# A change to a kernel

A Trainium2 kernel in Tile. Each change is traced through the code before it is run; then its result is given, and at the end why.

## The inputs

From the reference program:

~~~python
D_MODEL = 1024
BATCH = 1
SEQ = 256
DEPTH = 2
N_HEADS = 16
HEAD_DIM = D_MODEL // N_HEADS
ROPE_DIM = HEAD_DIM // 4
ROPE_THETA = 500000.0
ATTN_SCALE = HEAD_DIM ** -0.5
DILATED_PAIRS = ((128, 1), (512, 4), (2048, 16))
N_DIL = len(DILATED_PAIRS)
BAND_BLOCK = 128
MOBA_BLOCK = 256
MOBA_TOPK = 3
MOBA_QCHUNK = 128
D_FF = 2816
CONV_WIDTH = 3
RMS_EPS = 1e-6
N_LAYERS_A = (DEPTH + 1) // 2
N_LAYERS_B = DEPTH // 2
kernel_name = "hybrid_dilated_moba_convffn"
_drawn_inputs = setup_inputs
def setup_inputs(seed: int = 0) -> dict:
    key = jax.random.key(seed)
    ks = jax.random.split(key, 16)
    hd_all = N_HEADS * HEAD_DIM
    def w(k, shape, fan_in):
        return jax.random.normal(k, shape, jnp.float32) * fan_in ** -0.5
    def gain(k, shape):
        return 1.0 + 0.1 * jax.random.normal(k, shape, jnp.float32)
    return {
        'x': jax.random.normal(ks[0], (BATCH, SEQ, D_MODEL), jnp.float32),
        'attn_norm': gain(ks[1], (DEPTH, D_MODEL)),
        'a_w_qkv': w(ks[2], (N_LAYERS_A, D_MODEL, 3 * N_DIL * hd_all), D_MODEL),
        'a_q_norm': gain(ks[3], (N_LAYERS_A, N_DIL, HEAD_DIM)),
        'a_k_norm': gain(ks[4], (N_LAYERS_A, N_DIL, HEAD_DIM)),
        'a_w_o': w(ks[5], (N_LAYERS_A, hd_all, D_MODEL), hd_all),
        'b_w_qkv': w(ks[6], (N_LAYERS_B, D_MODEL, 3 * hd_all), D_MODEL),
        'b_q_norm': gain(ks[7], (N_LAYERS_B, HEAD_DIM)),
        'b_k_norm': gain(ks[8], (N_LAYERS_B, HEAD_DIM)),
        'b_w_o': w(ks[9], (N_LAYERS_B, hd_all, D_MODEL), hd_all),
        'ffn_norm': gain(ks[10], (DEPTH, D_MODEL)),
        'ffn_w_up': w(ks[11], (DEPTH, D_MODEL, 2 * D_FF), D_MODEL),
        'ffn_conv_w': w(ks[12], (DEPTH, CONV_WIDTH, 2 * D_FF), CONV_WIDTH),
        'ffn_conv_b': 0.01 * jax.random.normal(ks[13], (DEPTH, 2 * D_FF), jnp.float32),
        'ffn_w_down': w(ks[14], (DEPTH, D_FF, D_MODEL), D_FF),
    }
def setup_inputs(seed=0):
    import zlib
    import numpy as np
    out = dict(_drawn_inputs(seed))
    spreads = {}
    factors = {'a_q_norm': 2.836,
     'a_k_norm': 2.823,
     'b_q_norm': 3.488,
     'b_k_norm': 3.897,
     'ffn_conv_b': 5.261}
    for name, (base, spread) in spreads.items():
        noise = np.random.default_rng([zlib.crc32(name.encode()), seed]).standard_normal(out[name].shape)
        drawn = base * np.exp(spread * noise) if base else spread * noise
        out[name] = __import__('jax').numpy.asarray(drawn.astype(out[name].dtype))
    for name, factor in factors.items():
        out[name] = (out[name] * factor).astype(out[name].dtype)
    return out
~~~

## The kernel

This version passes the check below.

~~~python
from contextlib import ExitStack
import numpy as np
import concourse.bass as bass
import concourse.tile as tile
from concourse import mybir
from concourse.masks import make_identity
from concourse._compat import with_exitstack
F32 = mybir.dt.float32
F32R = mybir.dt.float32r
I32 = mybir.dt.int32
AF = mybir.ActivationFunctionType
ALU = mybir.AluOpType
AX = mybir.AxisListType
P = 128
D = 1024
S = 256
NH = 16
HD = 64
NG = 3
DFF = 2816
NFB = DFF // P
PK = 8 + 128 + 128 + 2 * 8 * NFB
EPS = 1e-6
HS = 4
SW = HS * HD
NSEC = NH // HS
NEG = -1.0e30
PAIRS = ((128, 1), (512, 4), (2048, 16))
RAW, WB, QB, TB, AHEAD = 4, 8, 5, 6, 5
def r32(ap):
    return ap.bitcast(F32)
class Stream:
    def __init__(self, nc, pool, srcs):
        self.nc, self.pool, self.srcs = nc, pool, srcs
        self.raw, self.parts = [], []
        self.taken = self.free = self.done = 0
        self.gone = set()
    def load(self, n=RAW):
        while len(self.raw) < min(len(self.srcs), self.done + n):
            src = self.srcs[len(self.raw)]
            t = self.pool.tile(list(src.shape), F32, name="raw", bufs=RAW)
            if len(src.shape) > 3 and src.shape[2] > 1:
                for i in range(src.shape[1]):
                    self.nc.sync.dma_start(t[:, i], src[:, i])
            else:
                self.nc.sync.dma_start(t, src)
            self.raw.append(t)
    def start(self, n=1):
        for _ in range(n):
            if len(self.parts) < min(len(self.srcs), self.free + WB):
                raw = self.raw[len(self.parts)]
                hi = self.pool.tile(list(raw.shape), F32R, name="whi", bufs=WB)
                lo = self.pool.tile(list(raw.shape), F32R, name="wlo", bufs=WB)
                self.nc.scalar.activation(hi, raw, AF.Copy)
                self.parts.append((hi, lo))
    def finish(self):
        while self.done < len(self.parts):
            hi, lo = self.parts[self.done]
            self.nc.vector.tensor_sub(lo, self.raw[self.done], r32(hi))
            self.done += 1
            self.load()
    def pump(self, n=1):
        self.start(n)
        self.finish()
    def take(self, n):
        while len(self.parts) < self.taken + n:
            k = len(self.parts)
            self.pump()
            assert len(self.parts) > k
        self.taken += n
        return [(i, *self.parts[i]) for i in range(self.taken - n, self.taken)]
    def release(self, *units):
        self.gone.update(u[0] for u in units)
        while self.free in self.gone:
            self.free += 1
@with_exitstack
def trunk_kernel(ctx, tc, x, attn_norm, a_w_qkv, a_w_o, b_w_qkv, b_w_o, ffn_norm, ffn_w_up, ffn_w_down,
                 pack, mask_a, mask_b, out):
    nc = tc.nc
    cp = ctx.enter_context(tc.tile_pool(name="cp", bufs=1))
    wp = ctx.enter_context(tc.tile_pool(name="wp", bufs=1))
    bp = ctx.enter_context(tc.tile_pool(name="bp", bufs=1))
    sp = ctx.enter_context(tc.tile_pool(name="sp", bufs=1))
    ps = ctx.enter_context(tc.tile_pool(name="ps", bufs=1, space=bass.MemoryType.PSUM))
    ctx.enter_context(tc.manual_schedule())
    def qkv_cols(w, k0, nk, c0, n, stride):
        row = w.shape[1]
        return bass.AP(tensor=w.tensor, offset=w.offset + k0 * P * row + c0,
                       ap=[[row, P], [P * row, nk], [stride, n], [1, SW]])
    def qkv_units(w, ng):
        h3 = ng * NH * HD
        for sec in range(NSEC):
            for g in range(ng):
                c0 = g * NH * HD + sec * SW
                yield from (qkv_cols(w, 2 * u, 2, c0, 2, h3) for u in range(4))
            c0 = 2 * h3 + sec * SW
            if ng == 3:
                yield from (qkv_cols(w, 2 * u, 2, c0, 2, NH * HD) for u in range(4))
                c0 += 2 * NH * HD
            yield from (qkv_cols(w, 4 * u, 4, c0, 1, SW) for u in range(2))
    OUT_UNITS = (((0, 0), (0, 1), (1, 0), (1, 1), (0, 2), (1, 2), (0, 3), (1, 3)),
                 ((0, 0), (1, 0), (0, 1), (1, 1), (0, 2), (1, 2), (0, 3), (1, 3)))
    def out_units(l, w):
        wv = w.rearrange("(k p) n -> p k n", p=P)
        for n, u in OUT_UNITS[l]:
            yield wv[:, 2 * u:2 * u + 2, n * 512:(n + 1) * 512]
    NPAIR = NFB // 2
    NT = 3
    def ffn_units(l):
        wu = ffn_w_up[l].rearrange("(k p) n -> p k n", p=P)
        wd = ffn_w_down[l].rearrange("(b p) n -> p b n", p=P)
        for f in range(NPAIR):
            d = 0 < f <= NPAIR - NT
            for j in range(2):
                c0 = j * DFF + f * 2 * P
                yield from (wu[:, 4 * h:4 * h + 4, c0:c0 + 2 * P] for h in range(2))
            if d:
                yield from (wd[:, 2 * (f - 1) + j, :] for j in range(2))
        for b in range(NFB - 2 * NT, NFB):
            yield wd[:, b, :]
    ws = Stream(nc, wp, [u for l, (q, ng, o) in enumerate(((a_w_qkv[0], NG, a_w_o[0]), (b_w_qkv[0], 1, b_w_o[0])))
                         for it in (qkv_units(q, ng), out_units(l, o), ffn_units(l)) for u in it])
    now = [0]
    first, pre, post = {}, {}, {}
    def at(table, dt, fn, *args):
        table.setdefault(now[0] + dt, []).append((fn, args))
    def turn(fn, pump=True):
        t = now[0]
        if pump:
            ws.start(1 if len(ws.parts) - ws.taken >= AHEAD else 2)
        for f, a in first.pop(t, ()):
            f(*a)
        ws.finish()
        for f, a in pre.pop(t, ()):
            f(*a)
        if fn is not None:
            fn()
        for f, a in post.pop(t, ()):
            f(*a)
        now[0] += 1
    xr = cp.tile([P, 2, D], F32, name="xr")
    def gain_row(eng, src, l):
        g = cp.tile([P, D], F32, name="gain", bufs=1)
        eng.dma_start(g, src[l:l + 1, :].to_broadcast([P, D]))
        return g
    def load_classes(c):
        for a in range(2):
            nc.sync.dma_start(xr[a * 64:(a + 1) * 64, c, :],
                              x[0].rearrange("(i a c) d -> a c i d", a=2, c=2)[a, c])
    load_classes(0)
    gain = gain_row(nc.sync, attn_norm, 0)
    ident = cp.tile([P, P], F32, name="ident")
    make_identity(nc, ident)
    ws.load(2)
    load_classes(1)
    ws.load()
    pk = cp.tile([P, PK], F32, name="pk")
    nc.gpsimd.dma_start(pk, pack)
    mA = cp.tile([P, 768], F32, name="mA")
    nc.gpsimd.dma_start(mA, mask_a)
    mB = cp.tile([P, 384], F32, name="mB")
    nc.gpsimd.dma_start(mB, mask_b)
    gcol = pk[:, 0:8].rearrange("p (j g) -> p j g", j=2)
    tabs = [pk[:, 8 + 64 * l:72 + 64 * l].rearrange("p (c j d) -> p c j d", c=2, j=2) for l in range(2)]
    gbf = pk[:, 136:264].rearrange("p (m d) -> p m d", d=16)
    cwT = [pk[:, 264 + l * 176:440 + l * 176] for l in range(2)]
    CG = cp.tile([P, 2, 4, 2, 16], F32, name="CG")
    SG = cp.tile([P, 2, 4, 2, 16], F32, name="SG")
    for tab, m0, m1 in ((tabs[0], 0, 6), (tabs[1], 6, 8)):
        for c in range(2):
            n = m1 - m0
            g = gbf[:, m0:m1]
            o = CG[:, c].rearrange("p g j d -> p (g j) d")[:, m0:m1]
            nc.gpsimd.tensor_mul(o, tab[:, c, 0:1, :].to_broadcast([P, n, 16]), g)
            o = SG[:, c].rearrange("p g j d -> p (g j) d")[:, m0:m1]
            nc.gpsimd.tensor_mul(o[:, :, 0:8], tab[:, c, 1:2, 0:8].to_broadcast([P, n, 8]), g[:, :, 8:16])
            nc.gpsimd.tensor_mul(o[:, :, 8:16], tab[:, c, 1:2, 8:16].to_broadcast([P, n, 8]), g[:, :, 0:8])
    gqk = cp.tile([P, 4], F32, name="gqk")
    nc.gpsimd.tensor_mul(gqk, gcol[:, 0, :], gcol[:, 1, :])
    nc.gpsimd.memset(gqk[0:16, :], 1.0)
    nc.gpsimd.memset(gqk[64:80, :], 1.0)
    MAGIC = 1597463007.0
    def rsqrt_heads(ssq, scale):
        e = nc.gpsimd
        shape = [P, 2 * HS]
        v = sp.tile(shape, F32, name="rs_v", bufs=2)
        e.tensor_scalar(v, ssq, scale, EPS, op0=ALU.mult, op1=ALU.add)
        yi = sp.tile(shape, I32, name="rs_y", bufs=2)
        e.tensor_scalar(yi, v.bitcast(I32), -0.5, MAGIC, op0=ALU.mult, op1=ALU.add)
        y = yi.bitcast(F32)
        for cubic in (True, False):
            t = sp.tile(shape, F32, name="rs_t", bufs=2)
            s = sp.tile(shape, F32, name="rs_s", bufs=2)
            y2 = sp.tile(shape, F32, name="rs_y2", bufs=2)
            e.tensor_mul(t, y, y)
            e.tensor_mul(t, t, v)
            if cubic:
                e.tensor_scalar(s, t, 0.375, -1.25, op0=ALU.mult, op1=ALU.add)
                e.tensor_mul(s, s, t)
                e.tensor_scalar(s, s, 1.875, None, op0=ALU.add)
            else:
                e.tensor_scalar(s, t, -0.5, 1.5, op0=ALU.mult, op1=ALU.add)
            e.tensor_mul(y2, s, y)
            y = y2
        return y
    def rsqrt_rows(acc, scale):
        w = sp.tile([P, 4], F32, name="rn_v", bufs=2)
        nc.vector.tensor_scalar(w[:, 0:1], acc[:, 0:1], 64 * scale, 64 * EPS, op0=ALU.mult, op1=ALU.add)
        nc.vector.scalar_tensor_tensor(w[:, 1:2], acc[:, 1:2], 64 * scale, w[:, 0:1], op0=ALU.mult, op1=ALU.add)
        yi = sp.tile([P, 1], I32, name="rn_i", bufs=2)
        nc.vector.tensor_scalar(yi, w[:, 1:2].bitcast(I32), -0.5, MAGIC - 2.0 ** 31, op0=ALU.mult, op1=ALU.add)
        nc.vector.tensor_scalar_mul(w[:, 2:3], w[:, 1:2], 0.25)
        nc.vector.tensor_scalar_mul(w[:, 3:4], w[:, 1:2], 0.0625)
        y = yi.bitcast(F32)
        for i in range(3):
            t = sp.tile([P, 1], F32, name="rn_t", bufs=2)
            nc.vector.scalar_tensor_tensor(t, y, w[:, i + 1:i + 2], y, op0=ALU.mult, op1=ALU.mult)
            y2 = sp.tile([P, 1], F32, name="rn_y", bufs=2)
            nc.vector.scalar_tensor_tensor(y2, t, -3.0, y, op0=ALU.add, op1=ALU.mult)
            y = y2
        return y
    class Norm:
        def __init__(self, dst, c, gain):
            self.dst, self.c, self.gain = dst, c, gain
            self.acc = sp.tile([P, 2], F32, name="nacc", bufs=2)
        def square(self, h):
            junk = sp.tile([P, 512], F32, name="sq", bufs=2)
            nc.scalar.activation(junk, xr[:, self.c, h * 512:(h + 1) * 512], AF.Square,
                                 accum_out=self.acc[:, h:h + 1])
        def scale(self):
            r = rsqrt_rows(self.acc, 1.0 / D)
            self.xn = []
            for h in range(2):
                xn = bp.tile([P, 512], F32, name="qk", bufs=4)
                sl = slice(h * 512, (h + 1) * 512)
                nc.vector.scalar_tensor_tensor(xn, xr[:, self.c, sl], r, self.gain[:, sl], op0=ALU.mult, op1=ALU.mult)
                self.xn.append(xn)
        def transpose(self, h):
            t = ps.tile([P, 512], F32, name="acc", bufs=3)
            for k in range(4):
                nc.tensor.transpose(t[:, k * P:(k + 1) * P], self.xn[h][:, k * P:(k + 1) * P], ident)
            split_T(self.dst, h * 4, 4, self.c, t)
        def finish(self):
            self.scale()
            for h in range(2):
                self.transpose(h)
    def split_T(dst, k0, nk, c, src_ps, spread=False):
        if spread:
            d = dst[:, k0:k0 + nk].rearrange("p k j (i a c) -> p j c k a i", a=2, c=2)[:, :, c]
            hi, lo = d[:, 0], d[:, 1]
            s = src_ps[:, 0:nk * P].rearrange("p (k a i) -> p k a i", a=2, i=64)
        else:
            cs = slice(c * P, (c + 1) * P)
            hi, lo = dst[:, k0:k0 + nk, 0, cs], dst[:, k0:k0 + nk, 1, cs]
            s = src_ps[:, 0:nk * P].rearrange("p (k t) -> p k t", t=P)
        nc.scalar.activation(hi, s, AF.Copy)
        nc.vector.tensor_sub(lo, s, r32(hi))
    def new_T():
        return cp.tile([P, 8, 2, S], F32R, name="xT", bufs=2)
    def new_acc():
        return ps.tile([P, 512], F32, name="acc", bufs=3)
    def mm3(acc, T, k, c, hi, lo, first, last):
        cs = slice(c * P, (c + 1) * P)
        nc.tensor.matmul(acc, T[:, k, 0, cs], hi, start=first, stop=False)
        nc.tensor.matmul(acc, T[:, k, 1, cs], hi, start=False, stop=False)
        nc.tensor.matmul(acc, T[:, k, 0, cs], lo, start=False, stop=last)
    def attention(xT, ng, g0, mask, chunk1):
        dil = ng == 3
        moff = 3 * P if dil else P
        aT = new_T()
        def product(n, done):
            nk = 4 // n
            nu = 8 // nk
            box = {}
            def part(c, u):
                def go():
                    if c == 0:
                        box[u] = ws.take(2)
                    if u == 0:
                        box["acc"] = new_acc()
                    for i, (_, hi, lo) in enumerate(box[u]):
                        for kk in range(nk):
                            k = (u + i) * nk + kk
                            mm3(box["acc"][:, 0:n * SW], xT, k, c, hi[:, kk].rearrange("p j n -> p (j n)"),
                                lo[:, kk].rearrange("p j n -> p (j n)"), k == 0, k == 7)
                    if c == 1:
                        ws.release(*box[u])
                    if u + 2 == nu:
                        done(c, box["acc"])
                return go
            for c in range(2):
                for u in range(0, nu, 2):
                    yield part(c, u)
        def qk_block(g, res):
            res.append(None)
            def done(c, acc):
                qk = bp.tile([P, 512], F32, name="qk", bufs=4)
                nc.scalar.activation(qk, acc, AF.Copy)
                sq = sp.tile([P, 512], F32, name="sq", bufs=2)
                nc.scalar.activation(sq, acc, AF.Square)
                at(first, 1, head_sums, c, qk, sq)
            def head_sums(c, qk, sq):
                ssq = sp.tile([P, 8], F32, name="qssq", bufs=2)
                nc.vector.tensor_reduce(ssq, sq.rearrange("p (h d) -> p h d", d=HD), axis=AX.X, op=ALU.add)
                at(pre, 1, rotate, c, qk, rsqrt_heads(ssq, 1.0 / HD))
            def rotate(c, qk, rs):
                t3 = qk.rearrange("p (h d) -> p h d", d=HD)
                nc.vector.tensor_mul(t3, t3, rs[:, :, None].to_broadcast([P, 8, HD]))
                t4 = qk.rearrange("p (j h d) -> p j h d", j=2, d=HD)
                ra = sp.tile([P, 2, HS, 16], F32, name="ra", bufs=1)
                rb = sp.tile([P, 2, HS, 16], F32, name="rb", bufs=1)
                cg = CG[:, c, g0 + g]
                sg = SG[:, c, g0 + g]
                nc.vector.tensor_mul(ra, t4[:, :, :, 0:16], cg[:, :, None, :].to_broadcast([P, 2, HS, 16]))
                for lo_, hi_ in ((0, 8), (8, 0)):
                    nc.vector.tensor_mul(rb[:, :, :, lo_:lo_ + 8], t4[:, :, :, hi_:hi_ + 8],
                                         sg[:, :, None, lo_:lo_ + 8].to_broadcast([P, 2, HS, 8]))
                nc.vector.tensor_add(t4[:, :, :, 0:16], ra, rb)
                at(post, 1, transpose, c, qk)
            def transpose(c, qk):
                if c == 0:
                    if dil and g > 0:
                        res[g] = [bp.tile([P, 2, 2, P], F32R, name="t0", bufs=TB) for _ in range(2)]
                    elif dil:
                        res[g] = [bp.tile([P, 2, 2, S], F32R, name="kT", bufs=QB) for _ in range(2)]
                    else:
                        res[g] = (bp.tile([P, 2, 2, P], F32R, name="t0", bufs=TB),
                                  bp.tile([P, 2, 2, P], F32R, name="t0", bufs=TB),
                                  bp.tile([P, 2, 2, S], F32R, name="kT", bufs=QB))
                tp = new_acc()
                for i in range(4):
                    nc.tensor.transpose(tp[:, i * P:(i + 1) * P], qk[:, i * P:(i + 1) * P], ident)
                q = tp[:, 0:2 * P].rearrange("p (r t) -> p r t", r=2)
                k = tp[:, 2 * P:4 * P].rearrange("p (r t) -> p r t", r=2)
                gk = gqk[:, g0 + g:g0 + g + 1]
                cs = slice(c * P, (c + 1) * P)
                def plain(t0):
                    nc.scalar.activation(r32(t0[:, 0]), q, AF.Copy)
                    nc.scalar.activation(r32(t0[:, 1]), k, AF.Copy, scale=gk)
                def split_q(hi, lo):
                    nc.scalar.activation(hi, q, AF.Copy)
                    nc.vector.tensor_sub(lo, q, r32(hi))
                def split_k(hi, lo):
                    nc.scalar.activation(hi, k, AF.Copy, scale=gk)
                    nc.vector.scalar_tensor_tensor(lo, k, gk, r32(hi), op0=ALU.mult, op1=ALU.subtract)
                if dil and g > 0:
                    plain(res[g][c])
                elif dil:
                    qT, kT = res[g]
                    split_k(kT[:, :, 0, cs], kT[:, :, 1, cs])
                    split_q(qT[:, :, 0, cs], qT[:, :, 1, cs])
                else:
                    t0, q1, kT = res[g]
                    split_k(kT[:, :, 0, cs], kT[:, :, 1, cs])
                    if c == 0:
                        plain(t0)
                    else:
                        split_q(q1[:, 0], q1[:, 1])
            yield from product(2, done)
        def v_block(n, res):
            def done(c, acc):
                if n == 2 or not dil:
                    res[c] = [bp.tile([P, SW], F32, name="v1", bufs=4)]
                    nc.scalar.activation(res[c][0], acc[:, 0:SW], AF.Copy)
                if n == 2:
                    t = bp.tile([P, 2, SW], F32, name="v2", bufs=3)
                    res[c].append(t)
                    for a in range(2):
                        r = slice(a * 64, (a + 1) * 64)
                        nc.scalar.activation(t[r, a], acc[r, SW:2 * SW], AF.Copy)
                elif dil:
                    t = res[c][1]
                    for a in range(2):
                        nc.scalar.activation(t[64 - a * 64:128 - a * 64, a], acc[a * 64:(a + 1) * 64, 0:SW], AF.Copy)
            yield from product(n, done)
        O, den = {}, {}
        def step_A(sec, c, heads, qkT, v):
            S2 = [ps.tile([P, 512], F32, name="S", bufs=2) for _ in range(2)]
            n = 3 * P if dil else (c + 1) * P
            cs = slice(c * P, (c + 1) * P)
            parts = ((0, 0), (1, 0), (0, 1))
            for i in range(0, len(heads), 2):
                two = [(S2[h % 2], i // 2 * n, slice(h % 2 * HD, h % 2 * HD + HD), h // 2) for h in heads[i:i + 2]]
                if not dil and c == 0:
                    t0 = qkT[0][0]
                    for s2, o, rows, pr in two:
                        nc.tensor.matmul(s2[:, o:o + n], r32(t0[rows, 0, pr]), r32(t0[rows, 1, pr]),
                                         start=True, stop=True)
                    continue
                for a, b in parts:
                    for s2, o, rows, pr in two:
                        q = qkT[0][0][rows, pr, a, cs] if dil else qkT[0][1][rows, a, pr]
                        k = qkT[0][-1][rows, pr, b]
                        nc.tensor.matmul(s2[:, o:o + S], q, k, start=(a + b == 0), stop=(b == 1))
                if dil:
                    for a in range(2):
                        r = slice(a * 64, (a + 1) * 64)
                        for j in range(2):
                            t = qkT[1 + (a + j) % 2][c]
                            for s2, o, rows, pr in two:
                                oj = o + S + j * 64
                                nc.tensor.matmul(s2[r, oj:oj + 64], r32(t[rows, 0, pr, r]), r32(t[rows, 1, pr, r]),
                                                 start=True, stop=True)
            at(first, 1, step_E, sec, c, heads, v, S2, n)
        def step_E(sec, c, heads, v, S2, n):
            if heads[0] == 0:
                den[sec, c] = sp.tile([P, HS], F32, name="den", bufs=4)
            sm = bp.tile([P, 768], F32, name="sm", bufs=2)
            mx = sp.tile([P, 4], F32, name="mx", bufs=2)
            nb_ = sp.tile([P, 4], F32, name="nbias", bufs=2)
            for i, h in enumerate(heads):
                sl = slice(i * n, (i + 1) * n)
                o = i // 2 * n
                nc.vector.tensor_tensor_reduce(
                    out=sm[:, sl], in0=S2[h % 2][:, o:o + n], in1=mask[:, c * moff:c * moff + n], op0=ALU.add,
                    op1=ALU.max, scale=1.0, scalar=-3.0e38, accum_out=mx[:, i:i + 1])
                nc.vector.tensor_scalar_mul(nb_[:, i:i + 1], mx[:, i:i + 1], -(HD ** -0.5))
                nc.scalar.activation(sm[:, sl], sm[:, sl], AF.Exp, bias=nb_[:, i:i + 1], scale=HD ** -0.5,
                                     accum_out=den[sec, c][:, h:h + 1])
            at(post, 1, step_T, sec, c, heads, v, sm, n)
        def step_T(sec, c, heads, v, sm, n):
            tot = n * len(heads)
            Tp = [ps.tile([P, 512], F32, name="PT", bufs=2) for _ in range((tot + 511) // 512)]
            for b in range(tot // P):
                o = b % 4 * P
                nc.tensor.transpose(Tp[b // 4][:, o:o + P], sm[:, b * P:(b + 1) * P], ident)
            at(pre, 1, step_V, sec, c, heads, v, Tp, tot)
        def step_V(sec, c, heads, v, Tp, tot):
            pT = bp.tile([P, 768], F32, name="pT", bufs=2)
            for i, t in enumerate(Tp):
                w = min(512, tot - i * 512)
                nc.scalar.activation(pT[:, i * 512:i * 512 + w], t[:, 0:w], AF.Copy)
            at(post, 1, step_C, sec, c, heads, v, pT)
        def step_C(sec, c, heads, v, pT):
            if heads[0] == 0:
                O[sec, c] = ps.tile([P, 512], F32, name="O", bufs=1)
            nblk = 3 if dil else c + 1
            for i, h in enumerate(heads):
                hs = slice(h * HD, (h + 1) * HD)
                blocks = [(pT[:, (i * nblk + b) * P:(i * nblk + b + 1) * P], v[b % 2][0][:, hs], slice(0, P))
                          for b in range(2 if dil else nblk)]
                if dil:
                    o = (i * nblk + 2) * P
                    blocks[1:1] = [(pT[:, o + a * 64:o + a * 64 + 64], v[c][1][:, a, hs], slice(a * 64, a * 64 + 64))
                                   for a in range(2)]
                for b, (p, vb, r) in enumerate(blocks):
                    nc.tensor.matmul(O[sec, c][r, hs], p, vb, start=(b == 0), stop=(b == len(blocks) - 1))
            if heads[-1] == HS - 1:
                at(pre, 1, step_N, sec, c)
        def step_N(sec, c):
            rd = sp.tile([P, HS], F32, name="rd", bufs=2)
            nc.vector.reciprocal(rd, den[sec, c])
            o = bp.tile([P, SW], F32, name="at", bufs=1)
            nc.vector.tensor_mul(o.rearrange("p (h d) -> p h d", d=HD),
                                 O[sec, c][:, 0:SW].rearrange("p (h d) -> p h d", d=HD),
                                 rd[:, :, None].to_broadcast([P, HS, HD]))
            at(post, 0 if sec == NSEC - 1 else 1, step_X, sec, c, o)
        def step_X(sec, c, o):
            tp = new_acc()
            for k in range(2):
                nc.tensor.transpose(tp[:, k * P:(k + 1) * P], o[:, k * P:(k + 1) * P], ident)
            split_T(aT, sec * 2, 2, c, tp, dil)
        if dil:
            plan = [(13, 0, (0, 1)), (17, 0, (2, 3)), (22, 1, (0, 1)), (26, 1, (2, 3))]
            last = [(13, 0, (0, 1)), (14, 0, (2, 3)), (15, 1, (0, 1)), (16, 1, (2, 3))]
        else:
            plan = [(5, 0, (0, 1, 2, 3)), (7, 1, (0, 1)), (9, 1, (2, 3))]
            last = [(5, 0, (0, 1, 2, 3)), (8, 1, (0, 1)), (10, 1, (2, 3))]
        for sec in range(NSEC):
            qk, v = [], [None, None]
            for s, c, heads in (plan if sec < NSEC - 1 else last):
                at(post, s + (1 if sec == 0 and ng == 1 and c == 1 else 0), step_A, sec, c, heads, qk, v)
            gens = [qk_block(g, qk) for g in range(ng)] + ([v_block(2, v)] if ng == 3 else []) + [v_block(1, v)]
            fns = [fn for gen in gens for fn in gen]
            if sec == 0:
                lead = fns[0:2] + (fns[4:5] if ng == 1 else [])
                fns = lead + [chunk1] + fns[2:4] + fns[len(lead) + 2:]
            for fn in fns:
                if fn is chunk1:
                    chunk1()
                else:
                    turn(fn, sec > 0 or fn not in lead)
        return aT
    def out_proj(aT, gain, dst, ng):
        acc, units = {}, {}
        norms = [Norm(dst, c, gain) for c in range(2)]
        def piece(c, *idx):
            def go():
                for n, u in idx:
                    if c == 0:
                        units[n, u] = ws.take(1)[0]
                    _, hi, lo = units[n, u]
                    if u == 0:
                        acc[n] = new_acc()
                    for kk in range(2):
                        k = 2 * u + kk
                        mm3(acc[n], aT, k, c, hi[:, kk], lo[:, kk], k == 0, k == 7)
                    if c == 1:
                        ws.release(units[n, u])
                    if u == 3:
                        sl = xr[:, c, n * 512:(n + 1) * 512]
                        nc.vector.tensor_add(sl, acc[n], sl)
                        norms[c].square(n)
                        if n == 1:
                            norms[c].scale()
                            if c == 0:
                                at(post, 2, norms[c].transpose, 0)
                                at(post, 3, norms[c].transpose, 1)
            return go
        U = OUT_UNITS[0 if ng == 3 else 1]
        if ng == 3:
            order = [(0, U[0:2]), (0, U[2:4]), (0, U[4:5]), (0, U[5:6]), (0, U[6:8])]
            order += [(1, ((n, u),)) for n in range(2) for u in range(3)]
            order.insert(9, None)
        else:
            order = [(0, U[0:2]), (0, U[2:3]), (0, U[3:4]), (0, U[4:5]), None, (0, U[5:6]), (0, U[6:8])]
            order += [(1, (U[0], U[2])), (1, U[4:5]), (1, U[1:2]), (1, (U[3], U[5]))]
        order.append((1, U[6:8]))
        for o in order:
            turn(piece(o[0], *o[1]) if o else None)
        for h in range(2):
            norms[1].transpose(h)
    def ffn(xT, l, end):
        cw = cwT[l]
        dacc = [[ps.tile([P, 512], F32, name=t, bufs=2) for _ in range(2)] for t in ("S", "PT")]
        acts, dw = {}, {}
        def up(f, j, e, st):
            def go():
                if e == 0:
                    st["u"], st["acc"] = ws.take(2), new_acc()
                    st["t"] = bp.tile([P, 512], F32, name="qk", bufs=4)
                o = st["acc"][:, e * S:(e + 1) * S]
                for k in range(8):
                    _, hi, lo = st["u"][k // 4]
                    es = slice(e * P, (e + 1) * P)
                    nc.tensor.matmul(o, hi[:, k % 4, es], xT[:, k, 0], start=(k == 0), stop=False)
                    nc.tensor.matmul(o, hi[:, k % 4, es], xT[:, k, 1], start=False, stop=False)
                    nc.tensor.matmul(o, lo[:, k % 4, es], xT[:, k, 0], start=False, stop=(k == 7))
                if e == 1:
                    ws.release(*st["u"])
                    at(first if f == NPAIR - 1 and j else pre, 1, conv, f, j, st)
            return go
        def conv(f, j, st):
            t = st["t"]
            us = [st["acc"][:, e * S:(e + 1) * S] for e in range(2)]
            ts = [t[:, e * S:(e + 1) * S] for e in range(2)]
            bs = [j * NFB + 2 * f + e for e in range(2)]
            for u, o, b in zip(us, ts, bs):
                nc.scalar.activation(o, u, AF.Identity, bias=cw[:, 132 + b:133 + b], scale=cw[:, 88 + b:89 + b])
            for d, first_tap in ((1, 44), (2, 0)):
                for u, o, b in zip(us, ts, bs):
                    nc.vector.scalar_tensor_tensor(o[:, d:S], u[:, 0:S - d], cw[:, first_tap + b:first_tap + b + 1],
                                                   o[:, d:S], op0=ALU.mult, op1=ALU.add)
            if j == 0:
                nc.scalar.activation(st["t"], st["t"], AF.Silu)
                acts[f] = st["t"]
            else:
                g = acts[f]
                nc.vector.tensor_mul(g, g, st["t"])
                ah = bp.tile([P, 2, 512], F32R, name="kT", bufs=QB)
                nc.scalar.activation(ah[:, 0], g, AF.Copy)
                nc.vector.tensor_sub(ah[:, 1], g, r32(ah[:, 0]))
                acts[f] = ah
        def down(b, c, ns=(0, 1)):
            f, e = divmod(b, 2)
            cs = slice(e * S + c * P, e * S + (c + 1) * P)
            if b not in dw:
                dw[b] = ws.take(1)[0]
            _, hi, lo = dw[b]
            for n in ns:
                o = dacc[c][n]
                sl = slice(n * 512, (n + 1) * 512)
                nc.tensor.matmul(o, acts[f][:, 0, cs], hi[:, sl], start=(b == 0), stop=False)
                nc.tensor.matmul(o, acts[f][:, 1, cs], hi[:, sl], start=False, stop=False)
                nc.tensor.matmul(o, acts[f][:, 0, cs], lo[:, sl], start=False, stop=(b == NFB - 1))
            if c == 1 and ns[-1] == 1:
                ws.release(dw[b])
        def downs(b):
            def go():
                for c in range(2):
                    down(b, c)
            return go
        for f in range(NPAIR):
            for j in range(2):
                st = {}
                for e in range(2):
                    turn(up(f, j, e, st))
                    if j == 1 and 0 < f <= NPAIR - NT:
                        turn(downs(2 * (f - 1) + e))
        rest = list(range(NFB - 2 * NT, NFB))
        def tail(c, bs, ns):
            def go():
                for b in bs:
                    down(b, c, ns)
                if bs[-1] == NFB - 1:
                    for n in ns:
                        sl = slice(n * 512, (n + 1) * 512)
                        nc.vector.tensor_add(xr[:, c, sl], dacc[c][n], xr[:, c, sl])
                        end(c, n)
            return go
        turn(tail(0, rest[0:2], (0, 1)))
        turn(tail(0, rest[2:4], (0, 1)))
        turn(tail(0, rest[4:], (0,)))
        turn(tail(0, rest[4:], (1,)))
        turn(tail(1, rest[0:2], (0, 1)))
        turn(tail(1, rest[2:4], (0, 1)))
        turn(tail(1, rest[4:], (0,)))
        turn(tail(1, rest[4:], (1,)))
    xT = new_T()
    norms = [Norm(xT, c, gain) for c in range(2)]
    def start():
        norms[1].square(0)
        norms[1].square(1)
    def ready(n):
        for h in range(2):
            n.transpose(h)
    for h in range(2):
        norms[0].square(h)
    norms[0].scale()
    ready(norms[0])
    ws.pump(2)
    start()
    ws.pump(1)
    norms[1].scale()
    aT = attention(xT, NG, 0, mA, lambda: ready(norms[1]))
    for c in range(2):
        nc.gpsimd.dma_start(xr[:, c, :], x[0, c * P:(c + 1) * P, :])
    gain = gain_row(nc.gpsimd, ffn_norm, 0)
    xT = new_T()
    out_proj(aT, gain, xT, NG)
    gain = gain_row(nc.gpsimd, attn_norm, 1)
    xT2 = new_T()
    norms2 = [Norm(xT2, c, gain) for c in range(2)]
    def end0(c, n):
        norms2[c].square(n)
        if n == 1:
            norms2[c].scale()
            if c == 0:
                at(post, 3, ready, norms2[0])
    ffn(xT, 0, end0)
    aT = attention(xT2, 1, 3, mB, lambda: ready(norms2[1]))
    gain = gain_row(nc.gpsimd, ffn_norm, 1)
    xT = new_T()
    out_proj(aT, gain, xT, 1)
    def end1(c, n):
        sl = slice(n * 512, (n + 1) * 512)
        nc.sync.dma_start(out[0, c * P:(c + 1) * P, sl], xr[:, c, sl])
    ffn(xT, 1, end1)
_INS = ["x", "attn_norm", "a_w_qkv", "a_w_o", "b_w_qkv", "b_w_o", "ffn_norm", "ffn_w_up", "ffn_w_down"]
def _rope():
    f = np.float32
    inv = f(500000.0) ** (-np.arange(0, 16, 2, dtype=f) / f(16))
    ang = np.arange(S, dtype=f)[:, None] * inv.astype(f)[None, :]
    cos, sin = np.cos(ang).astype(f), np.sin(ang).astype(f)
    return np.stack([np.concatenate([cos, cos], 1), np.concatenate([-sin, sin], 1)], 1)
def _pack(a_q_norm, a_k_norm, b_q_norm, b_k_norm, ffn_conv_w, ffn_conv_b):
    g = np.stack([np.concatenate([a_q_norm[0], b_q_norm]), np.concatenate([a_k_norm[0], b_k_norm])])
    col = np.tile(g.transpose(2, 0, 1).reshape(HD, 8), (2, 1))
    rope = _rope().reshape(S, 32)
    tab = [r.reshape(2, P, 32).transpose(1, 0, 2).reshape(P, 64) for r in (rope[_classes()], rope)]
    rows = np.broadcast_to(g[:, :, 0:16].transpose(1, 0, 2).reshape(1, 128), (P, 128))
    taps = np.concatenate([ffn_conv_w, ffn_conv_b[:, None]], 1).reshape(2, 4 * 2 * NFB, P)
    return np.concatenate([col, *tab, rows, taps[0].T, taps[1].T], 1)
def _classes():
    return np.concatenate([np.arange(r, S, 4) for r in (0, 2, 1, 3)])
def _constants():
    f = np.float32
    t = np.arange(S)[:, None]
    s = np.arange(S)[None, :]
    d = t - s
    ms = [np.where((d >= 0) & (d % dil == 0) & (d <= w), f(0), f(NEG)).astype(f) for w, dil in PAIRS]
    o = _classes()
    mask_a = []
    for c in range(2):
        q = o[c * P:(c + 1) * P]
        mask_a.append(ms[0][q][:, o])
        A, B = q[:64], q[64:]
        mask_a.append(np.block([[ms[1][A][:, A], ms[2][A][:, A]], [ms[2][B][:, B], ms[1][B][:, B]]]))
    mask_a = np.concatenate(mask_a, 1)
    caus = np.where(d >= 0, f(0), f(NEG)).astype(f)
    mask_b = np.concatenate([caus[:P, :P], caus[P:, :]], 1)
    return {"mask_a": mask_a, "mask_b": mask_b}
def kernel(**inputs):
    import concourse.bacc as _bacc
    from concourse.bass_utils import run_bass_kernel_spmd as _run
    nc = _bacc.Bacc("TRN2", target_bir_lowering=False, num_devices=1)
    arrays, args = {}, []
    inputs = {k: np.asarray(v) for k, v in inputs.items()}
    small = ("a_q_norm", "a_k_norm", "b_q_norm", "b_k_norm", "ffn_conv_w", "ffn_conv_b")
    more = {"pack": _pack(*(inputs[k] for k in small)), **_constants()}
    for name in _INS + list(more):
        a = np.ascontiguousarray(more[name] if name in more else inputs[name])
        arrays[f"in_{name}_dram"] = a
        args.append(nc.dram_tensor(f"in_{name}_dram", a.shape, mybir.dt.from_np(a.dtype), kind="ExternalInput").ap())
    args.append(nc.dram_tensor("out_0_dram", (1, S, D), F32, kind="ExternalOutput").ap())
    with tile.TileContext(nc) as tc:
        trunk_kernel(tc, *args)
    r = _run(nc, [arrays], core_ids=[0])
    return r.results[0]["out_0_dram"]
~~~

## The check

Each version is built for the chip and then run in the instruction-level simulator with its race detector on. The run must end, and the outputs must be finite and agree with the reference within bounds. A version can fail by a data race, a semaphore race, a deadlock, NaN or inf, wrong values, a read of memory that it has not written, or a refusal by the build. The simulator fills memory that was never written with NaN and refuses most reads of bytes that still belong to an earlier tile. Tile gives a tile its slot at its first write; tiles of one tag take their slots in the order in which the code first writes them, while other ready work may be reordered; a deadlock over slots is found when the kernel is built.

## Change 1, to the kernel above

~~~diff
--- before.py
+++ after.py
@@ -74,8 +74,8 @@
         while self.free in self.gone:
             self.free += 1
 @with_exitstack
-def trunk_kernel(ctx, tc, x, attn_norm, a_w_qkv, a_w_o, b_w_qkv, b_w_o, ffn_norm, ffn_w_up, ffn_w_down,
-                 pack, mask_a, mask_b, out):
+def trunk_kernel(ctx, tc, x, a_w_qkv, a_w_o, b_w_qkv, b_w_o, ffn_w_up, ffn_w_down, gains, pack, mask_a, mask_b,
+                 out):
     nc = tc.nc
     cp = ctx.enter_context(tc.tile_pool(name="cp", bufs=1))
     wp = ctx.enter_context(tc.tile_pool(name="wp", bufs=1))
@@ -139,20 +139,21 @@
             f(*a)
         now[0] += 1
     xr = cp.tile([P, 2, D], F32, name="xr")
-    def gain_row(eng, src, l):
-        g = cp.tile([P, D], F32, name="gain", bufs=1)
-        eng.dma_start(g, src[l:l + 1, :].to_broadcast([P, D]))
-        return g
-    def load_classes(c):
+    def load_classes(c, h):
+        cols = slice(h * 512, (h + 1) * 512)
         for a in range(2):
-            nc.sync.dma_start(xr[a * 64:(a + 1) * 64, c, :],
-                              x[0].rearrange("(i a c) d -> a c i d", a=2, c=2)[a, c])
-    load_classes(0)
-    gain = gain_row(nc.sync, attn_norm, 0)
+            nc.sync.dma_start(xr[a * 64:(a + 1) * 64, c, cols],
+                              x[0].rearrange("(i a c) d -> a c i d", a=2, c=2)[a, c, :, cols])
+    gn = cp.tile([P, 2, 2, 8], F32, name="gn")
+    load_classes(0, 0)
+    nc.gpsimd.dma_start(gn, gains.rearrange("p (m l k) -> p m l k", m=2, l=2))
+    ws.load(1)
+    load_classes(0, 1)
     ident = cp.tile([P, P], F32, name="ident")
     make_identity(nc, ident)
     ws.load(2)
-    load_classes(1)
+    for h in range(2):
+        load_classes(1, h)
     ws.load()
     pk = cp.tile([P, PK], F32, name="pk")
     nc.gpsimd.dma_start(pk, pack)
@@ -220,30 +221,33 @@
             y = y2
         return y
     class Norm:
-        def __init__(self, dst, c, gain):
-            self.dst, self.c, self.gain = dst, c, gain
+        def __init__(self, dst, c, gain, late):
+            self.dst, self.c, self.gain, self.late = dst, c, gain, late
             self.acc = sp.tile([P, 2], F32, name="nacc", bufs=2)
         def square(self, h):
             junk = sp.tile([P, 512], F32, name="sq", bufs=2)
             nc.scalar.activation(junk, xr[:, self.c, h * 512:(h + 1) * 512], AF.Square,
                                  accum_out=self.acc[:, h:h + 1])
         def scale(self):
-            r = rsqrt_rows(self.acc, 1.0 / D)
-            self.xn = []
-            for h in range(2):
-                xn = bp.tile([P, 512], F32, name="qk", bufs=4)
-                sl = slice(h * 512, (h + 1) * 512)
-                nc.vector.scalar_tensor_tensor(xn, xr[:, self.c, sl], r, self.gain[:, sl], op0=ALU.mult, op1=ALU.mult)
-                self.xn.append(xn)
+            self.r = rsqrt_rows(self.acc, 1.0 / D)
+            if not self.late:
+                self.xn = [bp.tile([P, 512], F32, name="qk", bufs=4) for _ in range(2)]
+                nc.vector.tensor_scalar(self.xn[0], xr[:, self.c, 0:512], self.r, None, op0=ALU.mult)
+                nc.scalar.activation(self.xn[1], xr[:, self.c, 512:1024], AF.Copy, scale=self.r)
         def transpose(self, h):
             t = ps.tile([P, 512], F32, name="acc", bufs=3)
+            src = xr[:, self.c, h * 512:(h + 1) * 512] if self.late else self.xn[h]
             for k in range(4):
-                nc.tensor.transpose(t[:, k * P:(k + 1) * P], self.xn[h][:, k * P:(k + 1) * P], ident)
-            split_T(self.dst, h * 4, 4, self.c, t)
-        def finish(self):
-            self.scale()
-            for h in range(2):
-                self.transpose(h)
+                nc.tensor.transpose(t[:, k * P:(k + 1) * P], src[:, k * P:(k + 1) * P], ident)
+            self.split(h, t)
+        def split(self, h, t):
+            cs = slice(self.c * P, (self.c + 1) * P)
+            for k in range(4):
+                hi, lo = (self.dst[:, h * 4 + k, i, cs] for i in range(2))
+                g = self.gain[:, h * 4 + k:h * 4 + k + 1]
+                s = t[:, k * P:(k + 1) * P]
+                nc.scalar.activation(hi, s, AF.Copy, scale=g)
+                nc.vector.scalar_tensor_tensor(lo, s, g, r32(hi), op0=ALU.mult, op1=ALU.subtract)
     def split_T(dst, k0, nk, c, src_ps, spread=False):
         if spread:
             d = dst[:, k0:k0 + nk].rearrange("p k j (i a c) -> p j c k a i", a=2, c=2)[:, :, c]
@@ -264,7 +268,7 @@
         nc.tensor.matmul(acc, T[:, k, 0, cs], hi, start=first, stop=False)
         nc.tensor.matmul(acc, T[:, k, 1, cs], hi, start=False, stop=False)
         nc.tensor.matmul(acc, T[:, k, 0, cs], lo, start=False, stop=last)
-    def attention(xT, ng, g0, mask, chunk1):
+    def attention(xT, norms, ng, g0, mask, chunk1):
         dil = ng == 3
         moff = 3 * P if dil else P
         aT = new_T()
@@ -295,9 +299,9 @@
             res.append(None)
             def done(c, acc):
                 qk = bp.tile([P, 512], F32, name="qk", bufs=4)
-                nc.scalar.activation(qk, acc, AF.Copy)
+                nc.scalar.activation(qk, acc, AF.Copy, scale=norms[c].r)
                 sq = sp.tile([P, 512], F32, name="sq", bufs=2)
-                nc.scalar.activation(sq, acc, AF.Square)
+                nc.scalar.activation(sq, acc, AF.Square, scale=norms[c].r)
                 at(first, 1, head_sums, c, qk, sq)
             def head_sums(c, qk, sq):
                 ssq = sp.tile([P, 8], F32, name="qssq", bufs=2)
@@ -359,19 +363,21 @@
             yield from product(2, done)
         def v_block(n, res):
             def done(c, acc):
+                rt = norms[c].r
                 if n == 2 or not dil:
                     res[c] = [bp.tile([P, SW], F32, name="v1", bufs=4)]
-                    nc.scalar.activation(res[c][0], acc[:, 0:SW], AF.Copy)
+                    nc.scalar.activation(res[c][0], acc[:, 0:SW], AF.Copy, scale=rt)
                 if n == 2:
                     t = bp.tile([P, 2, SW], F32, name="v2", bufs=3)
                     res[c].append(t)
                     for a in range(2):
                         r = slice(a * 64, (a + 1) * 64)
-                        nc.scalar.activation(t[r, a], acc[r, SW:2 * SW], AF.Copy)
+                        nc.scalar.activation(t[r, a], acc[r, SW:2 * SW], AF.Copy, scale=rt[r])
                 elif dil:
                     t = res[c][1]
                     for a in range(2):
-                        nc.scalar.activation(t[64 - a * 64:128 - a * 64, a], acc[a * 64:(a + 1) * 64, 0:SW], AF.Copy)
+                        r = slice(a * 64, (a + 1) * 64)
+                        nc.scalar.activation(t[64 - a * 64:128 - a * 64, a], acc[r, 0:SW], AF.Copy, scale=rt[r])
             yield from product(n, done)
         O, den = {}, {}
         def step_A(sec, c, heads, qkT, v):
@@ -483,7 +489,7 @@
         return aT
     def out_proj(aT, gain, dst, ng):
         acc, units = {}, {}
-        norms = [Norm(dst, c, gain) for c in range(2)]
+        norms = [Norm(dst, c, gain, False) for c in range(2)]
         def piece(c, *idx):
             def go():
                 for n, u in idx:
@@ -522,8 +528,36 @@
             norms[1].transpose(h)
     def ffn(xT, l, end):
         cw = cwT[l]
-        dacc = [[ps.tile([P, 512], F32, name=t, bufs=2) for _ in range(2)] for t in ("S", "PT")]
+        dacc = []
         acts, dw = {}, {}
+        st0 = [{"acc": ps.tile([P, 512], F32, name="PT", bufs=2)} for _ in range(2)]
+        box = {}
+        def first_up(c, j):
+            def go():
+                if c == 0:
+                    box[j] = ws.take(2)
+                if j == 0:
+                    box["acc"] = ps.tile([P, 512], F32, name="S", bufs=2)
+                acc = box["acc"]
+                for k in range(8):
+                    _, hi, lo = box[j][k // 4]
+                    mm3(acc[:, j * S:(j + 1) * S], xT, k, c, hi[:, k % 4], lo[:, k % 4], k == 0, k == 7)
+                if c == 1:
+                    ws.release(*box[j])
+                if j == 1:
+                    u = bp.tile([P, 512], F32, name="qk", bufs=4)
+                    nc.scalar.activation(u, acc, AF.Copy)
+                    at(post, 1, flip, c, u)
+            return go
+        def flip(c, u):
+            for j in range(2):
+                for e in range(2):
+                    o = e * S + c * P
+                    nc.tensor.transpose(st0[j]["acc"][:, o:o + P], u[:, j * S + e * P:j * S + e * P + P], ident)
+            if c == 1:
+                for j in range(2):
+                    st0[j]["t"] = bp.tile([P, 512], F32, name="qk", bufs=4)
+                    at(pre, 1, conv, 0, j, st0[j])
         def up(f, j, e, st):
             def go():
                 if e == 0:
@@ -564,6 +598,8 @@
         def down(b, c, ns=(0, 1)):
             f, e = divmod(b, 2)
             cs = slice(e * S + c * P, e * S + (c + 1) * P)
+            if not dacc:
+                dacc.extend([ps.tile([P, 512], F32, name=t, bufs=2) for _ in range(2)] for t in ("S", "PT"))
             if b not in dw:
                 dw[b] = ws.take(1)[0]
             _, hi, lo = dw[b]
@@ -580,12 +616,15 @@
                 for c in range(2):
                     down(b, c)
             return go
-        for f in range(NPAIR):
+        for c in range(2):
+            for j in range(2):
+                turn(first_up(c, j))
+        for f in range(1, NPAIR):
             for j in range(2):
                 st = {}
                 for e in range(2):
                     turn(up(f, j, e, st))
-                    if j == 1 and 0 < f <= NPAIR - NT:
+                    if j == 1 and f <= NPAIR - NT:
                         turn(downs(2 * (f - 1) + e))
         rest = list(range(NFB - 2 * NT, NFB))
         def tail(c, bs, ns):
@@ -607,30 +646,30 @@
         turn(tail(1, rest[4:], (0,)))
         turn(tail(1, rest[4:], (1,)))
     xT = new_T()
-    norms = [Norm(xT, c, gain) for c in range(2)]
-    def start():
-        norms[1].square(0)
-        norms[1].square(1)
+    norms = [Norm(xT, c, gn[:, 0, 0], True) for c in range(2)]
     def ready(n):
         for h in range(2):
             n.transpose(h)
-    for h in range(2):
-        norms[0].square(h)
-    norms[0].scale()
-    ready(norms[0])
-    ws.pump(2)
-    start()
+    def start(n):
+        for h in range(2):
+            n.square(h)
+        n.scale()
+    norms[0].transpose(0)
     ws.pump(1)
-    norms[1].scale()
-    aT = attention(xT, NG, 0, mA, lambda: ready(norms[1]))
+    norms[0].transpose(1)
+    ws.pump(1)
+    start(norms[0])
+    ws.pump(1)
+    def chunk1():
+        ready(norms[1])
+        start(norms[1])
+    aT = attention(xT, norms, NG, 0, mA, chunk1)
     for c in range(2):
         nc.gpsimd.dma_start(xr[:, c, :], x[0, c * P:(c + 1) * P, :])
-    gain = gain_row(nc.gpsimd, ffn_norm, 0)
     xT = new_T()
-    out_proj(aT, gain, xT, NG)
-    gain = gain_row(nc.gpsimd, attn_norm, 1)
+    out_proj(aT, gn[:, 1, 0], xT, NG)
     xT2 = new_T()
-    norms2 = [Norm(xT2, c, gain) for c in range(2)]
+    norms2 = [Norm(xT2, c, gn[:, 0, 1], True) for c in range(2)]
     def end0(c, n):
         norms2[c].square(n)
         if n == 1:
@@ -638,15 +677,16 @@
             if c == 0:
                 at(post, 3, ready, norms2[0])
     ffn(xT, 0, end0)
-    aT = attention(xT2, 1, 3, mB, lambda: ready(norms2[1]))
-    gain = gain_row(nc.gpsimd, ffn_norm, 1)
+    aT = attention(xT2, norms2, 1, 3, mB, lambda: ready(norms2[1]))
     xT = new_T()
-    out_proj(aT, gain, xT, 1)
+    out_proj(aT, gn[:, 1, 1], xT, 1)
     def end1(c, n):
         sl = slice(n * 512, (n + 1) * 512)
         nc.sync.dma_start(out[0, c * P:(c + 1) * P, sl], xr[:, c, sl])
     ffn(xT, 1, end1)
-_INS = ["x", "attn_norm", "a_w_qkv", "a_w_o", "b_w_qkv", "b_w_o", "ffn_norm", "ffn_w_up", "ffn_w_down"]
+_INS = ["x", "a_w_qkv", "a_w_o", "b_w_qkv", "b_w_o", "ffn_w_up", "ffn_w_down"]
+def _gains(*norms):
+    return np.concatenate([n.reshape(-1, P).T for n in norms], 1)
 def _rope():
     f = np.float32
     inv = f(500000.0) ** (-np.arange(0, 16, 2, dtype=f) / f(16))
@@ -687,7 +727,7 @@
     arrays, args = {}, []
     inputs = {k: np.asarray(v) for k, v in inputs.items()}
     small = ("a_q_norm", "a_k_norm", "b_q_norm", "b_k_norm", "ffn_conv_w", "ffn_conv_b")
-    more = {"pack": _pack(*(inputs[k] for k in small)), **_constants()}
+    more = {"gains": _gains(inputs["attn_norm"], inputs["ffn_norm"]), "pack": _pack(*(inputs[k] for k in small)), **_constants()}
     for name in _INS + list(more):
         a = np.ascontiguousarray(more[name] if name in more else inputs[name])
         arrays[f"in_{name}_dram"] = a
~~~

### Trace

1. Hunks in order.
- Signature: `attn_norm` and `ffn_norm` are replaced by `gains`.
- Loads: `gain_row` (tag `gain`, 4 KiB) goes; `gn` [128,2,2,8] comes in `cp`; `load_classes(c, h)` now loads halves of 512 columns.
- `Norm`: gains `late`. `scale` keeps `self.r`; the late form makes no `xn`. `transpose` reads `xr` when late. `split` multiplies by a gain column.
- `attention`: takes `norms`; the `qk`, `sq`, `v1` and `v2` evacuations take `scale=norms[c].r`.
- `out_proj`: passes `late=False`.
- `ffn`: `st0` on tag `PT`, `first_up` on tag `S`, `flip` transposes, `dacc` created lazily, pair loop from 1.
- Driver: transposes first, then `start` per chunk; `chunk1` does ready and start for chunk 1. Layer B passes `norms2`.
- Host: `_INS`, `_gains`, `more`.

2. Argument order. `_INS` gives x, a_w_qkv, a_w_o, b_w_qkv, b_w_o, ffn_w_up, ffn_w_down, and `more` gives gains, pack, mask_a, mask_b. That matches the signature. `_gains` turns each (2,1024) into (16,128), transposed to (128,16), and two of them make 32 columns. Column m*16 + l*8 + k holds gain l, element k*128+p. `gn[:, 0, 0]` is [128,8], indexed by `h * 4 + k`: the right contraction row for a transposed block.

3. Loads. Half loads cover columns 0:512 and 512:1024 of each class, four per class chunk. All of `xr` is written before the transposes and squares read it. `gn` is written by its DMA before `split` reads it as a [128,1] scale. `ws.load(1)`, `load(2)` and `load()` count up to 4 raw units, so `pump(1)` finds raw[0] present.

4. Mathematics of the late norm. xT holds x*g, and the product row t must be multiplied by r[t]. The accumulator has tokens in partitions, so a [128,1] scale per partition is correct. For the crossed v2 copy, input rows are `r` and the scale is `rt[r]`, both on the source token's rows, with the output on the other half. RMS of q uses `sq` scaled by the same r before squaring, since Square is func(scale*in). The values are consistent.

5. Lifetime of `self.r`. Who owns these bytes? `rsqrt_rows` is untouched by the diff. In its loop `for i in range(3)` it does `y2 = sp.tile([P, 1], F32, name="rn_y", bufs=2)` and returns the third. So `norms[0].r` is a tile of a two-slot tag. Number the tiles of the tag: `start(norms[0])` writes #0, #1, #2. #0 takes slot 0 and #1 takes slot 1; #0 ends once #1 has been computed from it, so #2 takes slot 0. `norms[0].r` is #2.

6. Later readers of #2. In section 0 of layer A, `product(2, done)` has nk=2, nu=4, yielding parts (0,0), (0,2), (1,0), (1,2). `lead = fns[0:2]` runs chunk 0 of group 0, and its `done(0)` reads #2. Then `chunk1()` runs: `ready(norms[1])` and `start(norms[1])`. After it come groups 1 and 2, v_block(2), v_block(1), and sections 1 to 3, each with a `done(0, acc)` that reads #2 again. The last reader of #2 is in v_block(1) of section 3.

7. The allocation inside `chunk1`. `start(norms[1])` reaches `n.scale()` and writes #3, #4, #5.
- #3: #1 was last read while making #2, so slot 1 is free.
- #4: computed by `scalar_tensor_tensor(y2, t, -3.0, y, ...)` with y = #3, so #3 is still live in slot 1. Slot 0 belongs to #2, whose release depends on all its accessors, the last of which is in section 3.
- So #4 has no slot until the section 3 activation has run.

8. Can that activation run before #4 is written? `done(1, acc)` of group 0, section 0 runs `nc.scalar.activation(qk, acc, AF.Copy, scale=norms[1].r)`, and `norms[1].r` is #5, which is made from #4. This stands ahead of the section 3 activation on ScalarE, where `tc.manual_schedule()` keeps the written order. VectorE also holds the #4 write ahead of every later `head_sums`, `rotate` and weight `lo` subtraction, and section 3's products need those `lo` parts. The cycle is #4, #5, chunk 1's evacuation, section 3's evacuation, release of #2, #4. A deadlock follows.

9. Could another tag absorb it? `rn_t`, `rn_v` and `rn_i` are consumed inside `rsqrt_rows`: `rn_v` has two slots and one tile per call. Only `rn_y` escapes. In the passing version r was read at once by the two `xn` operations in `scale`, so it ended before #4. The late form keeps it open. Layer B repeats the fault: `norms2[0].r` is held while `norms2[1].scale()` makes its second tile.

10. Remaining places. `out_proj` with `late=False` reads r immediately, and it cannot run before attention anyway. VectorE `tensor_scalar` and ScalarE Copy with a pointer scale have legal SBUF operands.

11. `ffn` first pair. `first_up(c, j)` puts tokens in partitions, with columns j*256 onward. `flip` moves block (j, e) to `st0[j]["acc"]` at e*256 + c*128, the layout `conv` reads. Both PT tiles get all 512 columns after c=1. j=0's group is complete before j=1's start in the same bank clears the bits; at that point only finished data remain, so nothing is lost. `dacc` takes S and PT when `down` first runs, in a turn after `conv(0, j)` has been issued. Units are taken j=0 then j=1 at c=0 (4 of 8 slots), in stream order. Nothing breaks here.

12. Space: `gain` frees 4 KiB and `gn` adds 128 bytes, so no growth. `qk` with four slots holds u for c=0 and c=1 and two `t` tiles, each ended in order.

13. Weighing. The only fault found is certain on every schedule: the two-slot `rn_y` ring cannot supply the second Newton tile of chunk 1 while chunk 0's r stays live through layer A. The forecast is that the slot cycle is found at the build, before any value is computed.

Verdict before the run: it deadlocks (chance of passing: 3 in 100).

### Result

The version deadlocked.

~~~text
DeadlockException: Deadlock detected!
Tile raw_312 (needed by I-313, InstDMACopy from kernel.py::44) is waiting for a slot of tag 'raw' (without tag= or offset=, a tile's tag is its name) of pool 'wp' (bufs=4); all of that tag's slots are held by raw_144, raw_164, raw_194, raw_215.
Tile rn_y_277 (needed by I-278, InstTensorScalarPtr from kernel.py::220) is waiting for a slot of tag 'rn_y' (without tag= or offset=, a tile's tag is its name) of pool 'sp' (bufs=2); all of that tag's slots are held by rn_y_188, rn_y_273.
If the tiles on a line above must be live at the same time, raise bufs= for their tag or give some of them another tag.
  line 736, in kernel: with tile.TileContext(nc) as tc:
~~~

## Trying a fix

Steps 5 to 8 found this fault: `rn_y_188` is their #2, `rn_y_273` their #3, and the waiting `rn_y_277` their #4, in a tag with bufs=2. The `raw_312` line likely follows, its weight subtractions queued behind #4. The escaping result needs its own tag, which also mends layer B.

~~~diff
--- before.py
+++ after.py
@@ -217,5 +217,5 @@
             t = sp.tile([P, 1], F32, name="rn_t", bufs=2)
             nc.vector.scalar_tensor_tensor(t, y, w[:, i + 1:i + 2], y, op0=ALU.mult, op1=ALU.mult)
-            y2 = sp.tile([P, 1], F32, name="rn_y", bufs=2)
+            y2 = sp.tile([P, 1], F32, name="rn_r" if i == 2 else "rn_y", bufs=2)
             nc.vector.scalar_tensor_tensor(y2, t, -3.0, y, op0=ALU.add, op1=ALU.mult)
             y = y2
~~~

Each call now leaves only its third tile open, in `rn_r`; its two `rn_y` tiles end inside the call. Two `rn_r` slots hold both chunks of a layer, and each later pair starts after the earlier pair's last reader in program order, with out_proj's pair short-lived. The extra slots are far smaller than the freed 4 KiB `gain`. The remaining risk is a second fault, hidden by the build stop, in the new `ffn` first pair or in values. Chance of passing: 88 in 100.

The patched version passed the check.

The pass confirms that `rn_r` with two slots cures the fault in both layers, since layer B's norms go through the same line. It gives up no part of the change: each later pair of `rn_r` tiles already depends, through its data, on the readers of the pair before. The first `ffn` pair and the gain columns ran only together with the rest, so none is proven alone, and the patched version was not run on a chip.

## Why change 1 failed

A slot comes free only after its tile's last accessor in the code, so a returned tile that stays in use takes one slot away from every call of its helper that comes before that accessor. The rule is Tile's slot release, which depends on all of a tile's accessors. Before the change, the two `xn` operations inside `scale` were those last readers, and they came before chunk 1's call.

On a chip. The build stops while the instructions are being ordered, so no program exists and nothing reaches a chip.

The trace in hindsight. Steps 5 to 8 decided it, and step 7 named the waiting tile exactly. Step 9 added that layer B repeats the fault with `norms2[0].r`. The failing build stopped before that could show by itself. The patched version keeps both long-lived values but holds them in `rn_r`, and its pass agrees with steps 2, 4 and 11 on gain columns, scaling and the first `ffn` pair, within the simulator.

To carry over. When a change keeps a helper's returned tile for later readers, count the slots of that tile's own tag against every later call of the helper that comes before the last reader, including the helper's intermediate tiles under the same name.
